# A change to a kernel

A Trainium2 kernel in raw Bass. Each change is traced through the code before it is run; then its result is given, and at the end why.

## The inputs

From the reference program:

~~~python
D_MODEL = 1024
BATCH = 1
SEQ = 256
DEPTH = 2
ATTN_WIDTH = D_MODEL // 2
RNN_WIDTH = D_MODEL - ATTN_WIDTH
DIFF_HEAD_DIM = 64
N_DIFF_HEADS = ATTN_WIDTH // (2 * DIFF_HEAD_DIM)
V_HEAD_DIM = 2 * DIFF_HEAD_DIM
ROT_DIM = DIFF_HEAD_DIM // 4
ROPE_THETA = 500000.0
LRU_BLOCK = 64
N_LRU_BLOCKS = RNN_WIDTH // LRU_BLOCK
CONV_WIDTH = 4
LRU_C = 8.0
D_FF = 4 * D_MODEL
PLE_DIM = 256
Q_BLOCK = 128
EPS = 1e-6
IN_WIDTH = 3 * ATTN_WIDTH + 2 * RNN_WIDTH
DEPTH_2 = 4
N_MIXERS = 3
N_A = (DEPTH_2 + 2) // 3
N_B = (DEPTH_2 + 1) // 3
N_C = DEPTH_2 // 3
N_HEADS = 16
HEAD_DIM = D_MODEL // N_HEADS
D_FF_2 = ((8 * D_MODEL // 3 + 127) // 128) * 128
ROT_DIM_2 = HEAD_DIM // 4
NEG = -1e30
MOBA_BLOCK = 256
MOBA_TOPK = 3
MOBA_Q_CHUNK = 32
MLA_Q_RANK = 384
MLA_KV_RANK = 256
MLA_NOPE = 64
MLA_ROPE = 32
MLA_V = 64
MLA_IN = MLA_Q_RANK + MLA_KV_RANK + MLA_ROPE
_drawn_inputs = setup_inputs
def setup_inputs(seed=0):
    out = dict(first_inputs(seed))
    for name, value in second_inputs(seed + 1).items():
        if name != "x":
            out[name + "_2"] = value
    return out
def setup_inputs(seed=0):
    import zlib
    import numpy as np
    out = dict(_drawn_inputs(seed))
    spreads = {}
    factors = {'lam_q': 3.231,
     'b_gate_a': 8.0,
     'b_gate_x': 8.0,
     'g_ple': 6.744,
     'norm_ffn1_2': 4.065,
     'norm_ffn2_2': 4.866,
     'mla_q_norm_2': 8.0,
     'mla_kv_norm_2': 8.0,
     'final_norm_2': 2.783}
    for name, (base, spread) in spreads.items():
        noise = np.random.default_rng([zlib.crc32(name.encode()), seed]).standard_normal(out[name].shape)
        drawn = base * np.exp(spread * noise) if base else spread * noise
        out[name] = __import__('jax').numpy.asarray(drawn.astype(out[name].dtype))
    for name, factor in factors.items():
        out[name] = (out[name] * factor).astype(out[name].dtype)
    return out
~~~

## The kernel

This version passes the check below. Parts that the changes do not touch are left out, as marked.

~~~python
import math
from contextlib import ExitStack
import numpy as np
import concourse.bass as bass
from concourse import mybir
P = 128
SEQ, D = 256, 1024
TT = SEQ // P
KT = D // P
CH = 2048
RAW, SPLIT = 6, 3
HALF = CH // 2
# ... lines 13 to 17 left out
HEADS, HD = 16, 64
MLA_QR, MLA_KVR, MLA_ROPE = 384, 256, 32
MLA_HD = HD + MLA_ROPE
# ... lines 21 to 27 left out
CHUNKS_MIX_A, CHUNKS_PLE = 14, 5
# ... lines 29 to 34 left out
N_NORMS = 3 * DEPTH_A + 1 + 3 * DEPTH_B + 1
# ... lines 36 to 38 left out
L_CONV, L_CONVB, L_BA, L_BX, L_LAM, L_SUB, L_END = 0, 16, 20, 24, 28, 32, 33
class Signals:
    def __init__(self, known, take):
        self.known, self.take = known, take
        self.sems, self.count, self.marks = {}, {}, {}
    def sem(self, name):
        if name not in self.sems:
            self.sems[name] = self.take(name)
            self.count[name] = 0
        return self.sems[name]
    def sig(self, name, key, by=1):
        sem = self.sem(name)
        self.count[name] += by
        assert (name, key) not in self.marks, (name, key)
        self.marks[name, key] = self.count[name]
        return sem, by
    def when(self, name, key):
        return self.sem(name), 1 if self.known is None else self.known[name, key]
# ... lines 57 to 69 left out
def write(nc, known, stream, x, pT, positions, gains, gains_T, lam_qk, lru_cols, gates, consts, out):
# ... lines 71 to 74 left out
    with ctx:
        def sb(name, shape, dt=f32):
            return ctx.enter_context(nc.sbuf_tensor(name, shape, dt))
        S = Signals(known, lambda name: ctx.enter_context(nc.semaphore(name)))
        sig, when = S.sig, S.when
# ... lines 80 to 86 left out
        big = sb("big", [P, 10256])
# ... lines 88 to 92 left out
        ropeA = sb("ropeA", [P, 2, SEQ])
# ... lines 94 to 103 left out
        def cut(at, *shape):
            n = int(np.prod(shape))
            v = big[:, at:at + n]
            if len(shape) == 2:
                return v.rearrange("p (a b) -> p a b", a=shape[0])
            if len(shape) == 3:
                return v.rearrange("p (a b c) -> p a b c", a=shape[0], b=shape[1])
            return v
        f_act, f_hid, f_gate, f_up, f_bg, f_bu, f_sum = [cut(512 * i, 512) for i in range(7)]
# ... lines 113 to 115 left out
        a_q, a_k = cut(0, 4, SEQ), cut(1024, 4, SEQ)
        a_v = cut(2048, TT, 512)
        a_gr, a_xc, a_r, a_i, a_a, a_th = [cut(3072 + 1024 * i, 4, SEQ) for i in range(6)]
        a_x = cut(9216, 4, SEQ + 3)
        a_bd = xn[:, 0, :].rearrange("p (m f) -> p m f", m=8)
        a_o = cut(5120, TT, 512)
        a_dump = cut(7168, 8, P)
        rb_cos, rb_sin = a_x[:, 0, 3:3 + SEQ], diag
        b_q, b_k, b_v = cut(0, KT, SEQ), cut(2048, KT, SEQ), cut(4096, TT, D)
        s_l, s_w = [[cut(6144 + 1536 * i + 768 * j, 2, CAUSAL) for j in range(2)] for i in range(2)]
        m_q, m_k, m_v = cut(0, HEADS, SEQ), cut(4096, HEADS, SEQ), cut(8192, TT, D)
        p_in = cut(4096, 2, SEQ)
        partner = [gain[:, 512 * j:512 * j + 512] for j in range(2)]
        m_pT = [cut(6144 + 2 * CAUSAL * i, 2, CAUSAL) for i in range(2)]
# ... lines 130 to 154 left out
        def split_lo(dve, c, j=0, i=0):
            k = c + j
            if isinstance(i, int) and k + RAW * i >= N_CHUNKS:
                return
            dve.wait_ge(hi_done, k + 1 + RAW * i)
            dve.tensor_tensor(w_lo[:, k % SPLIT, :], raw[:, k % RAW, :], w_hi[:, k % SPLIT, :],
                              ALU.subtract).then_inc(lo_done, 1)
# ... lines 162 to 277 left out
        def x_high(act, n, b):
            act.wait_ge(*when("transposed", (n, b)))
            for kt in (2 * b, 2 * b + 1):
                last = act.activation(xT[:, kt, 0, :], tb[:, b, (kt % 2) * SEQ:(kt % 2 + 1) * SEQ], ACT.Copy,
                                      scale=gain_T[:, n, kt:kt + 1])
# ... lines 283 to 286 left out
        def factor_act(act, n, kind):
            for t in range(TT):
                h_ready(act, n, t, 0)
                h_ready(act, n, t, 1)
                to = xn[:, t, :] if n != BRIDGE + 1 else cut(4096 + D * t, D)
                act.activation(to, h[:, t, :], ACT.Square, accum_out=ss[:, t:t + 1]).then_inc(*sig("sumsq", (n, t)))
            if n == BRIDGE + 1:
                for t in range(TT):
                    act.wait_ge(*when("gained", t))
                    act.activation(cut(4096 + D * (2 + t), D), xn[:, t, :], ACT.Square,
# ... lines 297 to 308 left out
        def spread(pe, n, to=tb[:, 3, 0:SEQ]):
# ... lines 310 to 315 left out
            dve.tensor_tensor(b, a, a, ALU.mult).then_inc(*sig("own", (key, "sq")))
            dve.wait_ge(*when("own", (key, "sq")))
            dve.tensor_tensor(b, b, mean, ALU.mult).then_inc(*sig("own", (key, "xm")))
            dve.wait_ge(*when("own", (key, "xm")))
            dve.tensor_scalar(b, b, -0.5, 1.5, ALU.mult, ALU.add).then_inc(*sig("own", (key, "nt")))
            dve.wait_ge(*when("own", (key, "nt")))
            dve.tensor_tensor(out_, b, a, ALU.mult).then_inc(*sig("own", (key, "rstd")))
# ... lines 323 to 332 left out
        def factor_dve(dve, n, kind):
# ... lines 334 to 338 left out
                dve.tensor_tensor(r2, first_rstd, first_rstd, ALU.mult).then_inc(*sig("own", "bridge0"))
# ... lines 340 to 342 left out
                dve.tensor_tensor(ss2, ss2, r2, ALU.mult).then_inc(*sig("own", "bridge1"))
# ... lines 344 to 346 left out
                dve.tensor_tensor(rstd, rstd, first_rstd, ALU.mult).then_inc(*sig("own", "bridge2"))
# ... lines 348 to 353 left out
            if kind == "mlp":
                dve.tensor_tensor(row_scale, rstd, rstd, ALU.mult).then_inc(*sig("own", (n, "scale")))
                dve.wait_ge(*when("own", (n, "scale")))
            if kind == "ffn":
                dve.tensor_scalar(row_scale, rstd, 0.5, None, ALU.mult).then_inc(*sig("own", (n, "scale")))
                dve.wait_ge(*when("own", (n, "scale")))
# ... lines 360 to 389 left out
        def residual(dve, n, c_last, scale=None):
            for nn in range(2):
                for t in range(TT):
# ... lines 393 to 399 left out
                    dve.scalar_tensor_tensor(hv, acc[:, 2 * t + nn, :], 1.0 if scale is None else scale[:, t:t + 1], hv,
# ... lines 401 to 478 left out
        def mlp_dve(dve, l, c, n):
# ... lines 480 to 493 left out
            with dve.Fori(0, (PAIRS_A - 1) // 3) as i:
                for j in range(3):
                    split_lo(dve, c, 2 * j + SPLIT, i)
                    hidden(j + 1, 1 + 2 * j, i)
                    split_lo(dve, c, 1 + 2 * j + SPLIT, i)
# ... lines 499 to 558 left out
        def ffn_dve(dve, f, c, n):
# ... lines 560 to 584 left out
            split_lo(dve, c, SPLIT)
            up_sum(0, 1)
            gate(0)
            split_lo(dve, c, 1 + SPLIT)
# ... lines 589 to 593 left out
            def turn(i):
                for j in range(2):
                    gate_sum(j + 1, 2 + 3 * j, i)
                    gate(j + 1, i)
                    split_lo(dve, c, 2 + 3 * j + SPLIT, i)
                    up_sum(j + 1, 3 + 3 * j, i)
                    hidden(j + 1, i)
                    split_lo(dve, c, 3 + 3 * j + SPLIT, i)
                    hidden_lo(j + 1, i)
                    if j == 0 or not (isinstance(i, int) and i == LAST_TURN):
                        split_lo(dve, c, 4 + 3 * j + SPLIT, i)
# ... lines 605 to 643 left out
        def end_act(act):
            def square(t, nn):
                h_ready(act, END, t, nn)
                part = slice(nn * 512, (nn + 1) * 512)
                return act.activation(cut(D * t + 512 * nn, 512), h[:, t, part], ACT.Square,
# ... lines 649 to 652 left out
            act.preload_act_table_set("sqrt_and_others")
# ... lines 654 to 659 left out
            for t in range(TT):
# ... lines 661 to 663 left out
                act.activation(xn[:, t, part], xn[:, t, part], ACT.Copy, scale=e_rstd[:, t:t + 1])\
# ... lines 665 to 689 left out
        def ple_act(act, l, c, n):
# ... lines 691 to 694 left out
            act.preload_act_table_set("sigmoid_and_others")
            act.wait_ge(*when("rstd", n))
            for nn in range(2):
                for t in range(TT):
# ... lines 699 to 702 left out
                    act.activation(xn[:, t, nn * 512:(nn + 1) * 512], acc[:, 2 * t + nn, :], ACT.Sigmoid,
                                   scale=rstd[:, t:t + 1]).then_inc(*sig("gate", (l, t, nn)))
            split_hi(act, c, 3 + SPLIT)
        def ple_dve(dve, l, c, n):
            dve.wait_ge(*when("p_hi", l))
            dve.tensor_tensor(cat[:, 6:8, 1, :], p_in, cat[:, 6:8, 0, :], ALU.subtract).then_inc(*sig("p_lo", l))
            for j in range(3):
                split_lo(dve, c, j + SPLIT)
# ... lines 711 to 719 left out
                    dve.tensor_tensor(g, tb[:, 2 * nn + t, :], g, ALU.mult).then_inc(*sig("own", ("ple", l, t, nn)))
# ... lines 721 to 724 left out
        def heads_out(pe, i, m, v, w):
# ... lines 726 to 728 left out
            o = [acc[HD * u:HD * u + HD, head_bank(g), at:at + SEQ] for u in range(2)]
            for u in range(2):
                hd = 2 * m + u
                pe.matmul(o[u], v[:, 0, hd * HD:(hd + 1) * HD], w(u)[:, 0:SEQ], start=True, stop=True)
            for u in range(2):
                hd = 2 * m + u
                last = pe.matmul(o[u][:, P:SEQ], v[:, 1, hd * HD:(hd + 1) * HD], w(u)[:, SEQ:CAUSAL], start=False,
# ... lines 736 to 773 left out
        def out_dve(dve, n, c):
# ... lines 775 to 781 left out
            split_lo(dve, c, 1 + SPLIT)
# ... lines 783 to 787 left out
        UNITS = KT * 2
        FED = 12
        BLOCKS = [[], [], [], [], [], [], [0, 1, 2, 3], list(range(4, 10)), list(range(10, 18))]
        def plan(turned, per_step, ahead):
            seq = []
            for e in range(3, FED):
                for u in range(UNITS):
                    if turned and u == 4 and (e - 1) % 3 == 0:
                        seq.append(("turn", e - 1))
                    seq.append(("product", e, u))
            first, rest = seq[:ahead], seq[ahead:]
            steps = []
            for p in range(HEADS // 2 + 1):
                units = rest[per_step * p:per_step * (p + 1)] + [("block", k) for k in BLOCKS[p]]
                n = -(-len(units) // 3)
                steps.append([units[0:n], units[n:2 * n], units[2 * n:]])
            return first, steps
        PLAN = {"moba": plan(True, 24, 6), "stick": plan(False, 22, 6)}
# ... lines 806 to 815 left out
        class Feed:
            def __init__(self, pe, kind, i, c, c_out):
                self.pe, self.kind, self.i, self.c, self.c_out = pe, kind, i, c, c_out
                self.first, self.steps = PLAN[kind]
# ... lines 820 to 834 left out
            def product(self, e, u, after=None):
# ... lines 836 to 846 left out
                if u == UNITS - 1:
# ... lines 848 to 862 left out
            def run(self, units):
                for unit in units:
                    if unit[0] != "turn":
                        {"product": self.product, "block": self.block}[unit[0]](*unit[1:])
            def begin(self, n):
                for u in range(UNITS):
                    self.product(0, u, x_ready(self.pe, n))
                for u in range(UNITS):
                    if u == 11:
                        spread(self.pe, n)
                    self.product(1, u)
                self.pe.wait_ge(*when("rb", n))
                for u in range(UNITS):
                    self.product(2, u)
                self.run(self.first)
            def some(self, p, part):
                self.run(self.steps[p][part])
        def shift(act, dst, bank, done):
            for a in range(0, P, HD):
                for to, of in ((a, a + HD // 2), (a + HD // 2, a)):
                    last = act.activation(dst[to:to + HD // 2, :], bank[of:of + HD // 2, :], ACT.Copy)
            last.then_inc(*sig("shifted", done))
        def take_dve(dve, kind, i, c, n, e):
            used(dve, c + e)
            by_rb(dve, two(q_or_k(e)), two(fed_bank(e)), n, e == 0,
                  HD ** -0.5 if (kind, e % 3) == ("stick", 0) else None).then_inc(*sig("taken", (i, e)))
# ... lines 889 to 893 left out
        def turn_tables(dve, i, n):
            dve.wait_ge(*when("rb", n))
            dve.tensor_tensor(ropeA[:, 0, :], rb, cst[:, C_COSM:C_COSM + SEQ], ALU.mult)
            dve.tensor_tensor(ropeA[:, 1, :], rb, cst[:, C_SINM:C_SINM + SEQ], ALU.mult).then_inc(*sig("own", ("tables", "b", i)))
            dve.wait_ge(*when("own", ("tables", "b", i)))
        def turn_dve(dve, i, c, e):
            b, r = two(q_or_k(e)), two(partner[e % 3])
            cos, sin = [ropeA[:, j, :].unsqueeze(1).to_broadcast([P, 2, SEQ]) for j in range(2)]
            dve.wait_ge(*when("shifted", (i, e)))
            dve.tensor_tensor(b, two(fed_bank(e)), cos, ALU.mult).then_inc(*sig("bank_read", (i, e)))
            dve.tensor_tensor(r, r, sin, ALU.mult).then_inc(*sig("own", ("turn", i, e)))
            dve.wait_ge(*when("own", ("turn", i, e)))
            dve.tensor_tensor(b, b, r, ALU.add).then_inc(*sig("turned", (i, e)))
        def v_take(act, i, c, e):
            used(act, c + e)
            g = e // 3
            for t in range(TT):
                last = act.activation(b_v[:, t, g * SEQ:(g + 1) * SEQ], fed_bank(e)[:, t * SEQ:(t + 1) * SEQ], ACT.Copy,
                                      scale=rstd[:, t:t + 1])
            last.then_inc(*sig("v_out", (i, g)))
        def feed_act(act, kind, i, c, c_out, units):
            for unit in units:
                if unit[0] == "product" and unit[2] == UNITS - 1:
# ... lines 917 to 925 left out
        def feed_dve(dve, kind, i, c, c_out, n, units):
            for unit in units:
                if unit[0] == "product" and unit[2] == UNITS - 1:
# ... lines 929 to 932 left out
                    if not (kind == "moba" and unit[1] == FED - 1):
                        split_lo(dve, c, unit[1] + SPLIT)
                if unit[0] == "turn":
                    turn_dve(dve, i, c, unit[1])
                if unit == ("block", 7):
                    split_lo(dve, c_out, SPLIT)
# ... lines 939 to 947 left out
        def qkv_dve(dve, kind, i, c, n):
            if kind == "moba":
                turn_tables(dve, i, n)
                split_lo(dve, c, SPLIT)
                turn_dve(dve, i, c, 0)
                turn_dve(dve, i, c, 1)
            else:
                take_dve(dve, kind, i, c, n, 0)
                split_lo(dve, c, SPLIT)
                take_dve(dve, kind, i, c, n, 1)
            split_lo(dve, c, 1 + SPLIT)
            split_lo(dve, c, 2 + SPLIT)
            feed_dve(dve, kind, i, c, c + FED, n, PLAN[kind][0])
        def of_head(buf):
            return lambda hd: buf[HD * (hd % 2):HD * (hd % 2 + 1), hd // 2, :]
        N_PAIRS = HEADS // 2
        def softmax_pe(pe, i, c_out, n, q, k, v, p_T, feed, qk_ready, v_ready):
            for p in range(N_PAIRS + 1):
                if p < N_PAIRS:
# ... lines 967 to 989 left out
                feed.some(p, 0)
                feed.some(p, 1)
# ... lines 992 to 996 left out
                feed.some(p, 2)
            out_rest(pe, i, c_out, n)
        def softmax_act(act, i, scale, p_T, joined, behind, behind_cat=None):
            for p in range(N_PAIRS + 1):
# ... lines 1001 to 1011 left out
                if p < N_PAIRS:
                    act.wait_ge(*when("top", (i, p)))
                    for u in range(2):
                        hd, dst = 2 * p + u, probs[:, 2 * (p % 2) + u, :]
                        act.activation(dst[:, 0:P], tb[:, u, 0:P], ACT.Exp, bias=nmx[:, hd, 0:1], scale=scale,
                                       accum_out=sm[:, hd, 0:1])
                        last = act.activation(dst[:, P:CAUSAL], tb[:, u, P:CAUSAL], ACT.Exp, bias=nmx[:, hd, 1:2],
                                              scale=scale, accum_out=sm[:, hd, 1:2])
                    last.then_inc(*sig("exps", (i, p)))
                for part in range(3):
                    behind(p, part)
                if p >= 2 and p % 2 == 0:
# ... lines 1024 to 1030 stand in the diff
                    dve.wait_ge(*when("scores", (i, p)))
                    dve.tensor_reduce(mx[:, pair, 0], tb[:, 0:2, 0:P], AX.X, ALU.max)
# ... lines 1033 to 1039 stand in the diff
                    dve.wait_ge(*when("own", ("rs", i, p)))
                    pr = probs[:, 2 * (p % 2):2 * (p % 2) + 2, :]
# ... lines 1042 to 1047 stand in the diff
                    cat_lo(dve, i, p // 2 - 1)
        def moba_p_T(m, u):
            return m_pT[m % 2] if u is None else m_pT[m % 2][:, u, :]
        def moba_pe(pe, i, c, n):
            feed = Feed(pe, "moba", i, c, c + FED)
            feed.begin(n)
            def qk_ready(p):
                if p % 2 == 0:
# ... lines 1056 to 1059 left out
            softmax_pe(pe, i, c + FED, n, of_head(b_q), of_head(b_k), b_v, moba_p_T, feed, qk_ready, v_ready)
        def moba_act(act, i, c, n):
            qkv_act(act, "moba", i, c, n)
            steps = PLAN["moba"][1]
            softmax_act(act, i, HD ** -0.5, moba_p_T, True,
                        lambda p, part: feed_act(act, "moba", i, c, c + FED, steps[p][part]))
            out_act(act, c + FED)
        def moba_dve(dve, i, c, n):
            qkv_dve(dve, "moba", i, c, n)
            steps = PLAN["moba"][1]
            def behind(p, part):
# ... lines 1071 to 1077 stand in the diff
        def stick_pe(pe, i, c, n):
            feed = Feed(pe, "stick", i, c, c + FED)
            feed.begin(n)
            q, k = of_head(b_q), of_head(b_k)
            for p in range(N_PAIRS + 1):
                if p < N_PAIRS:
                    if p % 2 == 0:
                        pe.wait_ge(*when("taken", (i, 3 * (p // 2) + 1)))
# ... lines 1086 to 1095 left out
                feed.some(p, 0)
# ... lines 1097 to 1110 left out
                feed.some(p, 1)
# ... lines 1112 to 1117 left out
                feed.some(p, 2)
            out_rest(pe, i, c + FED, n)
        def stick_act(act, i, c, n):
            qkv_act(act, "stick", i, c, n)
            steps = PLAN["stick"][1]
            def behind(p, part):
                feed_act(act, "stick", i, c, c + FED, steps[p][part])
            act.preload_act_table_set("natural_log_exp_and_others")
            for p in range(N_PAIRS + 1):
                if p < N_PAIRS:
# ... lines 1128 to 1133 left out
                    act.activation(e, e, ACT.Exp, scale=-1.0).then_inc(*sig("own_act", ("e", i, p)))
                    act.wait_ge(*when("own_act", ("e", i, p)))
                    act.activation(e, e, ACT.Ln, bias=1.0).then_inc(*sig("soft", (i, p)))
                behind(p, 0)
# ... lines 1138 to 1143 left out
                if p < N_PAIRS:
                    act.wait_ge(*when("keeps", (i, p)))
                    act.activation(keep_hi[:, :, :], s_l[p % 2], ACT.Copy).then_inc(*sig("keeps_hi", (i, p)))
                behind(p, 1)
                behind(p, 2)
# ... lines 1149 to 1151 left out
        def stick_dve(dve, i, c, n):
            qkv_dve(dve, "stick", i, c, n)
            steps = PLAN["stick"][1]
            def behind(p, part):
                feed_dve(dve, "stick", i, c, c + FED, n, steps[p][part])
            own_keys = strict.unsqueeze(1).unsqueeze(1).to_broadcast([P, 2, 2, P])
            for p in range(N_PAIRS + 1):
                if p < N_PAIRS:
# ... lines 1160 to 1163 left out
                    dve.scalar_tensor_tensor(L, z_banks(p), 0.0, e, ALU.max, ALU.add).then_inc(*sig("own", ("l", i, p)))
# ... lines 1165 to 1167 left out
                behind(p, 0)
                if p < N_PAIRS:
                    dve.wait_ge(*when("keeps_hi", (i, p)))
                    dve.tensor_tensor(keep_lo, L, keep_hi[:, :, :], ALU.subtract).then_inc(*sig("keeps_lo", (i, p)))
                behind(p, 1)
                behind(p, 2)
# ... lines 1174 to 1181 left out
        sq_kv, sq_q, kv_s = cut(2048, 512), cut(2560, 768), cut(3328, 512)
        lat_diag = cut(3840, SEQ)
        kr_buf = cut(9728, SEQ)
        kv_rb = flat_xn[:, 0:SEQ]
        turn_q, turn_k = ropeA[:, 0, :], cst[:, C_TURN:C_TURN + SEQ]
        LAT_FIRST = [("k", 0, 0), ("k", 0, 1), ("v", 0, 0), ("v", 0, 1), ("q", 0), ("q", 1)]
# ... lines 1188 to 1197 left out
        LAT_UNITS = [u for u in LAT_FIRST + [u for step in LAT_STEPS for part in step for u in part] if u[0] != "block"]
        LAT_BANK = {}
        for k_, unit in enumerate(LAT_UNITS):
            LAT_BANK[unit] = (3, 2, 0, 3, 2, 0)[k_] if k_ < len(LAT_FIRST) else (2, 0)[(k_ - len(LAT_FIRST)) % 2]
# ... lines 1202 to 1214 left out
        class LatFeed(Feed):
# ... lines 1216 to 1219 left out
            def run(self, units):
                for unit in units:
                    if unit[0] == "block":
                        self.block(unit[1])
                        continue
                    before = LAT_BEFORE[unit]
                    if before is not None:
                        lat_free(self.pe, self.i, before)
                    elif LAT_BANK[unit] == 0:
                        self.pe.wait_ge(*when("kr_in", self.i))
                        self.pe.wait_ge(*when("q_lo", (self.i, 0)))
                        self.pe.wait_ge(*when("lat_sq", (self.i, 1)))
                    {"q": self.q, "k": self.k, "v": self.v}[unit[0]](unit, *unit[1:])
            def some(self, p, part):
                self.run(LAT_STEPS[p][part])
# ... lines 1235 to 1282 left out
        def lat_act(act, i, c, units):
            for unit in units:
                if unit[0] == "q" and unit[1] in (2, 5):
                    split_hi(act, c, UP_Q[Q_ENDS[unit[1]]] + SPLIT)
                if unit[0] == "k":
# ... lines 1288 to 1290 left out
                    for u in range(2):
                        last = act.activation(m_k[0:HD, at_ + u:at_ + u + 3:2, :], two(lat_bank(unit)[HD * u:HD * u + HD, :]), ACT.Copy)
# ... lines 1293 to 1311 left out
        def lat_dve(dve, i, c, units):
            for unit in units:
                if unit[0] == "q":
                    lat_take(dve, i, c, unit[1])
                    if unit[1] in (2, 5):
                        split_lo(dve, c, UP_Q[Q_ENDS[unit[1]]] + SPLIT)
                if unit[0] == "v" and unit[2] == 1:
                    split_lo(dve, c, UP_KV[unit[1]] + SPLIT)
# ... lines 1320 to 1332 left out
        def mla_pe(pe, i, c, n):
# ... lines 1334 to 1339 left out
            for u, _ in enumerate(columns_by_steps(pe, c + 2, lambda f: acc[:, 1, f * SEQ:(f + 1) * SEQ], 2, KT, SEQ)):
                if u == 1:
                    lat_spread(pe, i, 0)
                if u == 8:
                    pe.wait_ge(*when("rb", n))
                    pe.wait_ge(*when("kr_terms", i))
                    pe.matmul(tb[:, 3, 0:SEQ], fold, kr_buf, start=True, stop=True).then_inc(*sig("kr_sum", i))
# ... lines 1347 to 1355 stand in the diff
                    pe.wait_ge(*when("k_taken", (i, p // 4, p % 4 // 2)))
                if p % 4 == 0:
                    pe.wait_ge(*when("k_rope", (i, p // 4)))
            def v_ready(m):
                if m % 4 == 0:
                    pe.wait_ge(*when("v_out", (i, m // 4, 1)))
            softmax_pe(pe, i, c + W_O, n, lambda hd: m_q[:, hd, :], lambda hd: m_k[:, hd, :], m_v,
                       lambda m, u: l_pT[u], feed, qk_ready, v_ready)
        def mla_act(act, i, c, n):
# ... lines 1365 to 1367 left out
            def q_hi(j, src):
                act.activation(q_T[:, j, 0, :], src, ACT.Copy, scale=gain_T[:, N_NORMS, 2 + j:3 + j])
# ... lines 1370 to 1380 left out
            for j in range(2):
                act.activation(kv_T[:, j, 0, :], kv_s[:, j * SEQ:(j + 1) * SEQ], ACT.Copy,
                               scale=gain_T[:, N_NORMS, j:j + 1]).then_inc(*sig("kv_hi", (i, j)))
# ... lines 1384 to 1388 left out
            lat_act(act, i, c, LAT_FIRST[0:1])
            root(1)
            lat_act(act, i, c, LAT_FIRST[1:2])
            split_hi(act, c, 2 + SPLIT)
            lat_act(act, i, c, LAT_FIRST[2:])
# ... lines 1394 to 1397 left out
        def mla_dve(dve, i, c, n):
# ... lines 1399 to 1403 left out
                dve.tensor_tensor(raw_ss, tb[:, k, 0:2], rstd2, ALU.mult).then_inc(*sig("own", ("lat_ss", i, k)))
# ... lines 1405 to 1407 left out
                dve.tensor_tensor(rk, s8[5][:, two_], rstd, ALU.mult).then_inc(*sig("own", ("lat_rk", i, k)))
# ... lines 1409 to 1416 left out
            dve.tensor_tensor(rstd2, rstd, rstd, ALU.mult).then_inc(*sig("own", ("rstd2", i)))
            dve.wait_ge(*when("own", ("rstd2", i)))
            stats(0)
            split_lo(dve, c, SPLIT)
# ... lines 1421 to 1435 left out
            split_lo(dve, c, 1 + SPLIT)
# ... lines 1437 to 1442 left out
            split_lo(dve, c, 2 + SPLIT)
            dve.wait_ge(*when("tables", i))
            lat_dve(dve, i, c, LAT_FIRST[4:])
            lat_dve(dve, i, c, LAT_FIRST[2:4])
            def behind(p, part):
                if (p, part) in ((5, 0), (7, 0)):
                    split_lo(dve, c, (UP_Q[2] if p == 5 else W_O) + SPLIT)
                if part == 1:
                    lat_dve(dve, i, c, LAT_STEPS[p][0] + LAT_STEPS[p][1])
            softmax_dve(dve, i, MLA_HD ** -0.5,
                        behind)
            out_dve(dve, n, c + W_O)
        X0, X1, G0, Q0, K0, G1, Q1, K1, V0, V1, Y0, Y1, O0, O1 = range(CHUNKS_MIX_A)
        A_DST = {X0: a_x, X1: a_x, G0: a_gr, G1: a_gr, Q0: a_q, Q1: a_q, K0: a_k, K1: a_k}
        A_BANK = {X0: tb[:, 0, :], X1: tb[:, 1, :], G0: tb[:, 2, :], Q0: tb[:, 3, :], K0: acc[:, 0, :], G1: acc[:, 1, :],
# ... lines 1458 to 1469 left out
        def mix_a_pe(pe, l, c, n):
            def product(j, between={}, after=None):
# ... lines 1472 to 1483 left out
            def scores(hd):
                q, k = [[b[HD * u:HD * u + HD, hd, :] for u in range(2)] for b in (a_q, a_k)]
# ... lines 1486 to 1524 left out
            product(X0, after=x_ready(pe, n))
            product(X1, {8: lambda: spread(pe, n)} if l == 0 else {}, after=second_half if l == 0 else None)
            product(G0, {2: lambda: spread(pe, n)} if l else {})
            pe.wait_ge(*when("rb", n))
            product(Q0)
            if l == 0:
                pe.wait_ge(*when("const_in", 0))
            product(K0, {7: lambda: rotate(Q0)})
# ... lines 1533 to 1539 left out
            rotate(K0)
            product(G1)
# ... lines 1542 to 1544 left out
            pe.wait_ge(*when("turned", ("a", l, Q0)))
            pe.wait_ge(*when("turned", ("a", l, K0)))
            scores(0)
            product(Q1)
            pe.wait_ge(*when("exps", ("a", l, 0)))
            scores(1)
            pe.wait_ge(*when("a_taken", (l, G0)))
            turn_weights(0)
            pe.wait_ge(*when("a_taken", (l, G1)))
            product(K1, {3: lambda: rotate(Q1)})
# ... lines 1555 to 1577 left out
        def mix_a_act(act, l, c, n):
# ... lines 1579 to 1582 left out
            def exps(hd):
# ... lines 1584 to 1586 left out
                for u in range(2):
                    m, dst = 2 * hd + u, probs[:, 2 * (hd % 2) + u, :]
                    act.activation(dst[:, 0:P], tb[:, u, 0:P], ACT.Exp, bias=nmx[:, m, 0:1], scale=HD ** -0.5,
                                   accum_out=sm[:, m, 0:1])
                    last = act.activation(dst[:, P:CAUSAL], tb[:, u, P:CAUSAL], ACT.Exp, bias=nmx[:, m, 1:2],
                                          scale=HD ** -0.5, accum_out=sm[:, m, 1:2])
# ... lines 1593 to 1598 left out
            def values(j):
                used(act, c + j)
                g = j - V0
                for t in range(TT):
                    last = act.activation(a_v[:, t, g * SEQ:(g + 1) * SEQ], A_BANK[j][:, t * SEQ:(t + 1) * SEQ], ACT.Copy,
                                          scale=rstd[:, t:t + 1])
# ... lines 1605 to 1615 left out
            def cat_high(g):
                act.wait_ge(*when("o_T", (l, g)))
                act.activation(cat[:, 2 * g:2 * g + 2, 0, :], two(tb[:, g, :]), ACT.Copy, scale=par[:, L_SUB:L_END])\
                   .then_inc(*sig("cat_hi", ("a", l, g)))
            def first_tap(t):
                act.wait_ge(*when("a_taken", (l, X0 if t < 2 else X1)))
                act.activation(a_xc[:, t, :], a_x[:, t, 0:SEQ], ACT.Identity, bias=par[:, L_CONVB + t:L_CONVB + t + 1],
                               scale=par[:, L_CONV + t:L_CONV + t + 1]).then_inc(*sig("tap", (l, t)))
            if l:
                split_hi(act, c, X0 + SPLIT)
            spread_act(act, n, "mix_a")
            if l == 0:
                split_hi(act, c, X1 + SPLIT)
# ... lines 1629 to 1635 stand in the diff
                split_hi(act, c, X1 + SPLIT)
# ... lines 1637 to 1642 stand in the diff
            for t in range(4):
                act.activation(a_r[:, t, :], r_bank(t), ACT.Sigmoid,
                               bias=par[:, L_BA + t:L_BA + t + 1]).then_inc(*sig("own_act", ("r", l, t)))
            act.wait_ge(*when("gates", (l, 1)))
            for t in range(4):
                last = act.activation(a_i[:, t, :], i_bank(t), ACT.Sigmoid, bias=par[:, L_BX + t:L_BX + t + 1])
            last.then_inc(*sig("gate_sig", l))
            act.wait_ge(*when("own_act", ("r", l, 3)))
            act.wait_ge(*when("factors", 0))
            for t in range(4):
                act.activation(a_a[:, t, :], a_r[:, t, :], ACT.Exp, scale=sp8n[:, 4 * l + t:4 * l + t + 1])
                last = act.activation(a_th[:, t, :], a_r[:, t, :], ACT.Tanh, scale=sp8[:, 4 * l + t:4 * l + t + 1])
# ... lines 1655 to 1662 left out
            act.wait_ge(*when("a_taken", (l, G0)))
# ... lines 1664 to 1693 left out
        def mix_a_dve(dve, l, c, n):
            par = lru_par[:, l, :]
            def take(j):
                used(dve, c + j)
                by_rb(dve, a_dst(j), two(A_BANK[j]), n, j == X0).then_inc(*sig("a_taken", (l, j)))
# ... lines 1699 to 1713 left out
            def stats(hd):
# ... lines 1715 to 1717 left out
                dve.tensor_reduce(mx[:, pair, 1], tb[:, 0:2, P:CAUSAL], AX.X, ALU.max).then_inc(*sig("own", ("mx", "a", l, hd)))
                dve.wait_ge(*when("own", ("mx", "a", l, hd)))
                dve.tensor_scalar(nmx[:, pair, :], mx[:, pair, :], -(HD ** -0.5), None, ALU.mult).then_inc(*sig("top", ("a", l, hd)))
# ... lines 1721 to 1754 left out
            if l:
                split_lo(dve, c, X0 + SPLIT)
            take(X0)
            take(X1)
            conv(0)
            conv(1)
            split_lo(dve, c, X1 + SPLIT)
            conv(2)
            conv(3)
            if l == 0:
                dve.wait_ge(*when("const_in", 0))
                dve.tensor_copy(bfc[:, 0, :], ident)
# ... lines 1767 to 1782 stand in the diff
            stats(0)
            dve.wait_ge(*when("decay", l))
            dve.scalar_tensor_tensor(a_th[:, :, :], a_r[:, :, :], 1.0, a_th[:, :, :], ALU.add, ALU.mult).then_inc(*sig("lru_m", l))
            if l == 0:
                dve.wait_ge(*when("factors", 0))
            weights(0)
            split_lo(dve, c, G1 + SPLIT)
# ... lines 1790 to 1792 left out
            dve.tensor_tensor(a_i[:, :, :], a_i[:, :, :], a_th[:, :, :], ALU.mult).then_inc(*sig("own", ("b", l)))
# ... lines 1794 to 1800 left out
            split_lo(dve, c, Q1 + SPLIT)
            take_head(0)
            split_lo(dve, c, K1 + SPLIT)
# ... lines 1804 to 1817 left out
            split_lo(dve, c, V0 + SPLIT)
            weights(3)
            sub_mean(0)
            split_lo(dve, c, V1 + SPLIT)
            take_head(2)
            sub_norm(0)
            take_head(3)
            split_lo(dve, c, Y0 + SPLIT)
            cat_low(0)
            sub_mean(1)
            sub_norm(1)
            cat_low(1)
# ... lines 1830 to 1844 stand in the diff
                steps[0] += 1
                ins.then_inc(*sig("own_pool", (part, steps[0])))
                pool.wait_ge(*when("own_pool", (part, steps[0])))
            return own
        def start_dots(pool):
            own = in_turn(pool, "dots")
            pool.wait_ge(*when("cols_in", 0))
            pool.wait_ge(*when("lam_in", 0))
            pool.wait_ge(*when("gain_T_in", 0))
            prod = cut(512, 256)
            own(pool.tensor_tensor(prod, cut(0, 256), cut(256, 256), ALU.mult))
            terms, n_ = prod.rearrange("p (a d) -> p a d", a=4), HD // 2
            while n_ > 1:
                own(pool.tensor_tensor(terms[:, :, 0:n_], terms[:, :, 0:n_], terms[:, :, n_:2 * n_], ALU.add))
                n_ //= 2
            pool.tensor_tensor(dots.unsqueeze(2), terms[:, :, 0:1], terms[:, :, 1:2], ALU.add).then_inc(*sig("dots", 0))
            lam_of = lru_par[:, :, L_LAM:L_SUB]
            over, under = [t8.rearrange("p (l t) -> p l t", l=2) for t8 in (t8a, t8b)]
            own(pool.tensor_scalar(over, lam_of, 0.0, None, ALU.max))
            own(pool.tensor_scalar(under, lam_of, 0.0, None, ALU.min))
            pool.tensor_tensor(t8a, t8a, t8b, ALU.subtract).then_inc(*sig("lam_abs", 0))
# ... lines 1866 to 1880 left out
        def start_angles(pool):
# ... lines 1882 to 1884 left out
            ang, turns, angc, tmp = cut(1024, SEQ), cut(1280, SEQ), cut(1536, SEQ), cut(1792, SEQ)
            own(pool.tensor_copy(ang, ropeA[:, 1, :].bitcast(mybir.dt.int32)))
# ... lines 1887 to 1900 left out
            pool.tensor_scalar(angc, tmp, -1.0, math.pi / 2, ALU.mult, ALU.add).then_inc(*sig("angle", 0))
# ... lines 1902 to 1906 left out
        hi_done, lo_done, chunk_used = S.sem("hi_done"), S.sem("lo_done"), S.sem("chunk_used")
# ... lines 1908 to 1934 left out
                    sp.wait_ge(*when("end_half", 0))
                sp.dma_start(out[t * P:(t + 1) * P, :], xn[:, t, :]).then_inc(*sig("stored", t, 16))
            sp.wait_ge(*when("stored", TT - 1))
        @block.gpsimd
        def _(pool):
            pool.memset(a_x[:, :, 0:3], 0.0).then_inc(*sig("zeroed", "x"))
            pool.wait_ge(*when("half_in", 0))
            pool.dma_start(ropeA[:, 1, :].bitcast(mybir.dt.int32), positions.partition_broadcast(P)).then_inc(*sig("places_in", 0, 16))
            pool.wait_ge(raw_full[1], 16)
            pool.dma_start(lru_par[:, :, :], lru_cols).then_inc(*sig("cols_in", 0, 16))
            pool.dma_start(cut(0, 512), lam_qk.partition_broadcast(P)).then_inc(*sig("lam_in", 0, 16))
            start_angles(pool)
            start_dots(pool)
            for kind, l, c, n in PHASES:
                if kind == "mix_a":
                    pool.wait_ge(*when("sumsq", (n, 1)))
                    pool.dma_start(a_bd, gates[l, :, :]).then_inc(*sig("gates_in", l, 16))
                    if l == 0:
                        start_factors(pool)
                if n == BRIDGE + 1:
                    pool.wait_ge(*when("gain_in", BRIDGE))
# ... lines 1956 to 1963 left out
                if kind == "ple":
                    pool.wait_ge(*when("h_new", (n - 1, 1, 1)))
                    pool.dma_start(p_in, pT[l, :, :, :]).then_inc(*sig("p_in", l, 16))
                    if l == DEPTH_A - 1:
                        pool.dma_start(gain[:, :], gains[0, :].partition_broadcast(P)).then_inc(*sig("gain_in", BRIDGE, 16))
                if kind == "mla":
                    pool.wait_ge(*when("kr_done", l))
                    for g in range(2):
                        pool.tensor_copy(m_k[HD:P, 8 * g:8 * g + 8, :],
                                         kr_buf[HD:P, :].unsqueeze(1).to_broadcast([P - HD, 8, SEQ]))\
                            .then_inc(*sig("k_rope", (l, g)))
                    pool.wait_ge(*when("h_new", (n + 1, 1, 1)))
                    pool.dma_start(gain[:, :], gains[1, :].partition_broadcast(P)).then_inc(*sig("gain_in", N_NORMS - 1, 16))
# ... lines 1977 to 1990 left out
        def _(act):
            act.dma_start(cst[:, 0:C_ROT], consts[:, 0:C_ROT]).then_inc(*sig("ident_in", 0, 16))
            act.dma_start(gain_T[:, :, :], gains_T).then_inc(*sig("gain_T_in", 0, 16))
            act.preload_act_table_set("sqrt_and_others")
# ... lines 1995 to 2023 left out
        def _(dve):
            dve.memset(warm, 0.0).then_inc(*sig("warm", 0))
            last_kind = None
            for kind, l, c, n in PHASES:
                if n == 0:
# ... lines 2029 to 2041 left out
                    split_lo(dve, 2)
                    split_lo(dve, 3)
                elif kind != "end":
                    norm_dve(dve, n, last_kind)
                    if last_kind not in ("ffn", "mlp"):
                        split_lo(dve, c, -2 + SPLIT)
                    else:
                        dve.wait_ge(lo_done, c - 1 + SPLIT)
                    if kind != "mlp":
                        split_lo(dve, c, -1 + SPLIT)
                if kind == "mlp":
                    split_lo(dve, c, -1 + SPLIT)
# ... lines 2054 to 2067 left out
def constants():
# ... lines 2069 to 2071 left out
    half_ = HD // 8
    for h0 in (0, HD):
# ... lines 2074 to 2077 left out
    c[:, C_FOLD:C_FOLD + P] = (k >= HD) & (m >= HD) & (k % MLA_ROPE == m % MLA_ROPE)
# ... lines 2079 to 2084 left out
    r = HD // 4
# ... lines 2086 to 2088 left out
    for f in (0, HD):
        for half_ in range(2):
            c[f + half_ * (r // 2):f + (half_ + 1) * (r // 2), C_FREQ] = inv
            rows_ = slice(f + half_ * (HD // 2), f + half_ * (HD // 2) + r // 2)
# ... lines 2093 to 2096 left out
    c[:HD, C_TURN:C_TURN + SEQ] = 1.0
    c[HD:, C_TURN:C_TURN + SEQ] = np.concatenate([np.cos(ang), np.cos(ang), -np.sin(ang), np.sin(ang)])
# ... lines 2099 to 2103 left out
def partners_apart(w):
    at, half_ = np.arange(HD), HD // 8
    at[half_:2 * half_], at[HD // 2:HD // 2 + half_] = at[HD // 2:HD // 2 + half_].copy(), at[half_:2 * half_].copy()
    return w.reshape(w.shape[0], -1, HD)[:, :, at].reshape(w.shape)
# ... lines 2108 to 2112 left out
def lay_stream(a):
# ... lines 2114 to 2131 left out
    for i in range(DEPTH_B):
        swiglu("ffn1", i)
        kind = MIXERS[i]
        if kind == "mla":
# ... lines 2136 to 2141 left out
            uq = np.concatenate([uq, uq[..., HD:][..., swap]], -1).transpose(1, 2, 0, 3).reshape(P, 3, CH)
            up_q = [uq[:, j] for j in range(3)]
            ukv = a["mla_w_ukv_2"][0].reshape(MLA_KVR, HEADS, 2, HD).transpose(0, 2, 1, 3)
# ... lines 2145 to 2160 left out
def lay_out(a):
# ... lines 2162 to 2170 left out
    for l in range(DEPTH_A):
# ... lines 2172 to 2175 left out
        for m, name in enumerate(("w_gate_a", "w_gate_x")):
            for g in range(8):
                o = HD * (g % 2)
                bd[o:o + HD, 4 * m + g // 2, o:o + HD] = a[name][l][g]
        gates.append(bd.reshape(P, 8 * P))
    p = a["p"][:, 0]
    return {
# ... lines 2183 to 2188 left out
        "lam_qk": np.concatenate([a["lam_q"].reshape(-1), a["lam_k"].reshape(-1)]),
# ... lines 2190 to 2193 left out
def kernel(**inputs):
    import concourse.bacc as bacc
    from concourse.bass_utils import run_bass_kernel_spmd as run
# ... lines 2197 to 2204 left out
    r = run(nc, [{"in_" + k: v for k, v in arrays.items()}], core_ids=[0])
    return r.results[0]["out"].reshape(1, SEQ, D)
~~~

## The check

Each version is built for the chip and then run in the instruction-level simulator with its race detector on. The run must end, and the outputs must be finite and agree with the reference within bounds. A version can fail by a data race, a semaphore race, a deadlock, NaN or inf, wrong values, a read of memory that it has not written, or a refusal by the build. The simulator fills memory that was never written with NaN and refuses most reads of bytes that still belong to an earlier tile. The race detector takes semaphore waits and drains, with what follows from them, as order. Queue order serves between TensorE's matmuls and transposes, except in the row-tile case below; on another engine it does not order a compute instruction's write after an earlier compute instruction's read, whatever the distance. It also counts as data races, when nothing orders them, two engines on one PSUM bank and 32-partition quadrant, reads included; two matmuls from different row tiles of one tiling mode into one bank and quadrant; and two Pool instructions in which different Q7 cores both read or both write the same 16 partitions, the cores being counted from each operand's start partition. A wait on an engine's compute instruction covers its earlier compute instructions. Most reads of SBUF or PSUM bytes last written under another tensor's name are refused, padding included.

## Change 1, to the kernel above

~~~diff
--- before.py
+++ after.py
@@ -1024,7 +1024,7 @@
                     cat_hi(act, i, p // 2 - 1)
                     if behind_cat is not None:
                         behind_cat(p)
-        def softmax_dve(dve, i, scale, behind):
+        def softmax_dve(dve, i, scale, behind, weights_first=()):
             for p in range(N_PAIRS + 1):
                 if p < N_PAIRS:
                     pair = slice(2 * p, 2 * p + 2)
@@ -1033,7 +1033,8 @@
                     dve.tensor_reduce(mx[:, pair, 1], tb[:, 0:2, P:CAUSAL], AX.X, ALU.max).then_inc(*sig("own", ("mx", i, p)))
                     dve.wait_ge(*when("own", ("mx", i, p)))
                     dve.tensor_scalar(nmx[:, pair, :], mx[:, pair, :], -scale, None, ALU.mult).then_inc(*sig("top", (i, p)))
-                behind(p, 0)
+                if p not in weights_first:
+                    behind(p, 0)
                 if p < N_PAIRS:
                     dve.wait_ge(*when("exps", (i, p)))
                     dve.reciprocal(rs[:, pair, :], sm[:, pair, :]).then_inc(*sig("own", ("rs", i, p)))
@@ -1042,6 +1043,8 @@
                     dve.tensor_tensor(pr[:, :, 0:P], pr[:, :, 0:P], rs[:, pair, 0:1].to_broadcast([P, 2, P]), ALU.mult)
                     dve.tensor_tensor(pr[:, :, P:CAUSAL], pr[:, :, P:CAUSAL], rs[:, pair, 1:2].to_broadcast([P, 2, SEQ]),
                                       ALU.mult).then_inc(*sig("weights", (i, p)))
+                if p in weights_first:
+                    behind(p, 0)
                 behind(p, 1)
                 behind(p, 2)
                 if p >= 2 and p % 2 == 0:
@@ -1071,7 +1074,9 @@
                 if (p, part) == (6, 1):
                     split_lo(dve, c, FED - 1 + SPLIT)
                 feed_dve(dve, "moba", i, c, c + FED, n, steps[p][part])
-            softmax_dve(dve, i, HD ** -0.5, behind)
+            key_turns = [p for p in range(N_PAIRS) if any(u[0] == "product" and u[2] == UNITS - 1 and u[1] % 3 == 1
+                                                          for u in steps[p][0])]
+            softmax_dve(dve, i, HD ** -0.5, behind, key_turns)
             out_dve(dve, n, c + FED)
         def z_banks(p):
             return tb[:, 2 * (p % 2):2 * (p % 2) + 2, 0:CAUSAL]
@@ -1347,9 +1352,9 @@
             feed = LatFeed(pe, i, c)
             feed.run(LAT_FIRST[0:1])
             lat_sum(pe, i, 1, [sq_q[:, j * SEQ:(j + 1) * SEQ] for j in range(3)])
-            feed.run(LAT_FIRST[1:5])
+            feed.run(LAT_FIRST[1:4])
             lat_spread(pe, i, 1)
-            feed.run(LAT_FIRST[5:])
+            feed.run(LAT_FIRST[4:])
             def qk_ready(p):
                 pe.wait_ge(*when("pair_taken", (i, p)))
                 if p % 2 == 0:
@@ -1629,7 +1634,6 @@
                 act.wait_ge(*when("cols_in", 0))
                 for t in range(4):
                     first_tap(t)
-                start_act(act)
             else:
                 for t in range(4):
                     first_tap(t)
@@ -1637,6 +1641,8 @@
             split_hi(act, c, G0 + SPLIT)
             raw_copy(Q0)
             split_hi(act, c, Q0 + SPLIT)
+            if l == 0:
+                start_act(act)
             raw_copy(K0)
             split_hi(act, c, K0 + SPLIT)
             act.wait_ge(*when("gates", (l, 0)))
@@ -1767,16 +1773,23 @@
                 dve.tensor_copy(tri_r[:, :], tri)
                 dve.tensor_copy(bfc[:, 1, :], cst[:, C_CAUSNEG:C_CAUSNEG + P])
                 dve.tensor_copy(bfc[:, 2, :], cst[:, C_STRNEG:C_STRNEG + P]).then_inc(*sig("masks", 0))
+                take(G0)
+                split_lo(dve, c, G0 + SPLIT)
+                split_lo(dve, c, Q0 + SPLIT)
                 dve.wait_ge(*when("sines", 0))
             dve.tensor_tensor(rb_cos, rb, ropeA[:, 0, :], ALU.mult)
             dve.tensor_tensor(rb_sin, rb, ropeA[:, 1, :], ALU.mult).then_inc(*sig("own", ("tables", l)))
             dve.wait_ge(*when("own", ("tables", l)))
-            take(G0)
-            split_lo(dve, c, G0 + SPLIT)
+            if l:
+                take(G0)
+                split_lo(dve, c, G0 + SPLIT)
             turn(Q0)
-            split_lo(dve, c, Q0 + SPLIT)
-            split_lo(dve, c, K0 + SPLIT)
+            if l:
+                split_lo(dve, c, Q0 + SPLIT)
+                split_lo(dve, c, K0 + SPLIT)
             turn(K0)
+            if l == 0:
+                split_lo(dve, c, K0 + SPLIT)
             dve.wait_ge(*when("gate_sig", l))
             dve.tensor_tensor(a_i[:, :, :], a_i[:, :, :], a_xc[:, :, :], ALU.mult).then_inc(*sig("own", ("ix", l)))
             take(G1)
@@ -1830,15 +1843,16 @@
             split_lo(dve, c, Y1 + SPLIT)
             residual(dve, n, c + O1)
         def start_act(act):
+            act.wait_ge(*when("angle", 0))
+            act.activation(ropeA[:, 1, :], cut(1024, SEQ), ACT.Sin)
+            act.activation(ropeA[:, 0, :], cut(1536, SEQ), ACT.Sin).then_inc(*sig("sines", 0))
+            act.preload_act_table_set("natural_log_exp_and_others")
             act.wait_ge(*when("dots", 0))
             act.activation(dexp, dots, ACT.Exp).then_inc(*sig("dexp", 0))
             act.wait_ge(*when("lam_abs", 0))
             act.activation(t8b, t8a, ACT.Exp, scale=-1.0).then_inc(*sig("own_act", "st0"))
             act.wait_ge(*when("own_act", "st0"))
             act.activation(t8b, t8b, ACT.Ln, bias=1.0).then_inc(*sig("lam_ln", 0))
-            act.wait_ge(*when("angle", 0))
-            act.activation(ropeA[:, 1, :], cut(1024, SEQ), ACT.Sin)
-            act.activation(ropeA[:, 0, :], cut(1536, SEQ), ACT.Sin).then_inc(*sig("sines", 0))
         def in_turn(pool, part):
             steps = [0]
             def own(ins):
~~~

### Trace

1. The hunks in order.
 - `softmax_dve` gains `weights_first`. For listed p, `behind(p, 0)` runs after the weights are written.
 - `moba_dve` builds `key_turns` and passes it.
 - `mla_pe`: `lat_spread(pe, i, 1)` moves ahead of unit ("q", 0).
 - `mix_a_act`, l == 0: `start_act` moves from after `first_tap` to after `raw_copy(Q0)` and `split_hi(act, c, Q0 + SPLIT)`, just before `raw_copy(K0)`.
 - `mix_a_dve`, l == 0: `take(G0)` and two `split_lo` calls move ahead of `wait_ge(*when("sines", 0))`, and the K0 split moves after `turn(K0)`.
 - `start_act`: the two Sins come first, then a table preload, then the waits on "dots" and "lam_abs".

2. Which steps does `key_turns` name? In the moba plan, turns for e-1 = 3, 6, 9 are inserted at e = 4, 7, 10. The last product (u = 15) of e = 4, 7, 10 stands at sequence index 32, 81, 130. Less the 6 units ahead, that is 26, 75, 124. At 24 per step these are p = 1, 3, 5 at offsets 2, 3, 4. With n = 8 (7 at p = 5), all lie in part 0, so `key_turns` = [1, 3, 5].

3. Can DVE block at "exps" (i, 1) while ACT needs `behind(1, 0)`? ACT emits the exps of p before its own `behind(p, part)`. It needs "top" (i, p), which DVE signals before either position. ACT's earlier work is `behind(0, ·)`, fed by PE steps of p = 0, and DVE has already served those. PE's scores of p precede `feed.some(p, 0)`. Pair 2 needs e = 3 and 4, and DVE still finishes e = 4 within p = 1. No cycle shows. The `split_lo` calls keep their relative order, since parts 1 and 2 still follow part 0. The weights touch `probs`, `rs` and `sm`; the feed touches `b_q`, `b_k`, `gain` halves and `w_lo`. These are disjoint.

4. `lat_spread(pe, i, 1)`: `LAT_FIRST[1:4]` is ("k",0,1), ("v",0,0), ("v",0,1). `LAT_FIRST[4:]` is ("q",0), ("q",1). All units still run once in order, so `LAT_BANK` is unchanged: 3, 2, 0, 3, 2, 0. ACT reaches `root(1)` after only ("k",0,0), which PE has already produced, and `lat_sum` 1 precedes, so the spread's input does not depend on ("q",0). The spread's bank and waits are left out, and nothing printed turns this into a fault.

5. `mix_a_dve` splits at l == 0. Chunks are X0..K0 = 0..4. `split_lo(G0 + SPLIT)` handles 5 and `split_lo(Q0 + SPLIT)` handles 6. Can DVE wait for ever on `hi_done` for 6? ACT issues that high split before `start_act`, after `raw_copy(Q0)`, which needs only PE's product of Q0, and the low half of that chunk was made in the start. The counter order 5, 6, 7 on `lo_done` is kept. `take(G0)` writes inside `a_gr`, 3072 to 4096 of `big`, clear of the angles at 1024 to 2048 and of the lambda area at 0 to 768. `rb` was already waited on by the earlier take of X0. This part closes.

6. Angles against `a_k` (1024 to 2048). ACT's Sins read `cut(1024, SEQ)` and `cut(1536, SEQ)`. If `raw_copy(K0)` writes `a_k`, a write after a read on ACT's own queue needs a wait. It has one: `act.wait_ge(*when("own_act", "st0"))` comes after the Sins and covers them. DVE's `turn(K0)` comes later than "sines". Closed.

7. Lambda area against `a_q` (0 to 1024). Pool's program is `lam_in` into `cut(0, 512)`, then `start_angles(pool)`, then `start_dots(pool)`. The last reads `cut(0, 256)` and `cut(256, 256)`, writes `prod = cut(512, 256)`, folds it repeatedly, and signals "dots". `a_q = cut(0, 4, SEQ)` is the same memory. Who orders the first writes of `a_q` after this?

8. Before the change, ACT waited for "dots" in `start_act` ahead of `raw_copy(Q0)`. "sines" was signalled after that wait, so DVE's `wait_ge(*when("sines", 0))` carried "dots" as well. Both protections held for `turn(Q0)`.

9. After the change, "sines" follows only `act.wait_ge(*when("angle", 0))`. "angle" is signalled in `start_angles`, which Pool runs before `start_dots`. A wait on it covers earlier Pool compute instructions, not later ones. So "sines" says nothing about the dots.

10. DVE then runs `turn(Q0)`, whose result goes to `a_q`: `A_DST` maps Q0 there, and `scores` reads `a_q` after "turned" Q0. The body of `turn` is left out. Its inputs are Q0's copy from ACT, the rotation of that copy by PE and the two tables. The rotation runs inside `product(K0, {7: lambda: rotate(Q0)})`, which depends on Q0's copy from ACT, issued before `start_act`. The `raw_copy` body is left out too. If it writes `a_q`, it races even earlier. "dots" is awaited only later on ACT's queue.

11. Does another edge carry the dots? `hi_done` for chunk 6 precedes `start_act`. "masks" and "const_in" concern constants, whose issue is not printed. "gates_in" is issued by Pool after `start_dots`, but the gate products appear to belong to the omitted lines after `product(K0)`, too late for `rotate(Q0)` inside it. "cols_in" and "zeroed" are issued before the dots. `turn(K0)` is behind "dots" because `raw_copy(K0)` follows `start_act`, but Q0's copy, which `turn(Q0)` takes in, comes before it. No printed line closes the gap.

12. The overlap is real in bytes: Pool reads and writes columns 0 to 767 on all partitions, and the Q0 result covers 0 to 1023. The Trainium skill's architecture page says engines run in parallel and synchronise only through semaphores, so early arrival of the lambda data does not count as order.

13. `start_act` otherwise: the values are unchanged. "dexp" and "lam_ln" come later, while `start_factors` and the later waits on "factors" follow them, so there is no cycle. The added preload selects a set holding exp and ln.

14. Weighing: the feed reorder, the MLA move and the splits hold. The lost "dots" order ahead of the Q0 writes into columns 0 to 1023 is a race that a happens-before detector reports whatever the timing. Only an unseen wait could close it. The forecast is a data race between Pool's `start_dots` and the writer of `a_q` for Q0.

Verdict before the run: it fails with a data race (chance of passing: 17 in 100).

### Result

The version failed with a data race.

~~~text
RaceCondition: Single-core race (core 0)
WRITE(big) without proper synchronization with prior op WRITE(big) that updates lam_in to 16, but this WRITE only waited on lam_in >= 0. The prior op is SDMA packets on SWDGE queue 0 (qPoolDynamic) engines 0,1,2,3,4,5,6,7,8,9,10,11,12,13,14,15 (#2 on engine 0).
Prior Instruction I-144 :  PL DMACopy out=[dt.float32@big_set:[[10256, 128], [1, 512]]] in=[dt.float32@in_lam_qk_set:[[0, 128], [1, 512]]] queue=qPoolDynamic mode=Copy oob_is_err=True cce_op=AluOpType.bypass single_packet=False ant_dge_precooked=False  update:S[lam_in]+=16
Current Instruction I-11026 : ACT Activation wait:S[chunk_used]>=4 out=[dt.float32@big_set:[[10256, 128], [1, 512]]] in=[dt.float32@tb_set+1536:[[2048, 128], [1, 512]], 0, 1, 0] func=ActivationFunctionType.Copy  update:S[a_raw]++1
~~~

## Trying a fix

Steps 8 to 11 found it. The current instruction, reading `tb` at 1536 after `chunk_used` >= 4, is `raw_copy(Q0)`, the earlier writer suspected in step 10. The prior one is the `lam_in` DMA. Moving `start_act` removed its "dots" wait; restored there, it covers the DMA and Pool's later use.

~~~diff
--- before.py
+++ after.py
@@ -1640,4 +1640,6 @@
                 split_hi(act, c, X1 + SPLIT)
             split_hi(act, c, G0 + SPLIT)
+            if l == 0:
+                act.wait_ge(*when("dots", 0))
             raw_copy(Q0)
             split_hi(act, c, Q0 + SPLIT)
~~~

"dots" is signalled after Pool waited for `lam_in` and did its multiply and folds, so the copy and the later `turn(Q0)` follow every use of columns 0 to 767. Pool's path to "dots" needs nothing from the moved `start_act`, and the old order waited for it even earlier, so no deadlock is expected. The remaining risk is a fault the first one hid, chiefly the bank of the moved `lat_spread`, whose body is left out. Chance of passing: 77 in 100.

The patched version passed the check.

The run confirms that the "dots" wait removes the race and that no hidden fault fails the check; the patched version was not run on a chip. It cures the fault. It gives up part of the change: ACT passes "dots" before `start_act`, so the Sins again follow the dots. Of "every use of columns 0 to 767", only Pool's lambda work is shown, and "needs nothing" rests partly on lines left out of `start_angles`.

## Why change 1 failed

A write must be ordered after the DMA's write to the same bytes, by a semaphore wait or a drain that covers the DMA, or by what follows from them. The message asks for that order as "proper synchronization". In the original kernel, ACT's wait on "dots", reached before Q0's copy, covered the lambda load.

A chip would be exposed too: the Trainium skill's architecture page calls unsynchronised access to one memory a real hazard. A late DMA would overwrite queries, or the dots would read queries as lambdas. That damage was not run.

The trace in hindsight. The forecast was right. Steps 7 to 10 decided it. Step 10 rested on the omitted `raw_copy` and put `turn(Q0)` on DVE first; the result settles that ACT's copy is the reported writer, the case it held as "it races even earlier". Step 12 is false in "the Q0 result covers 0 to 1023", repeated in step 14: the message prints `[1, 512]` with no offset on `big`, so the copy covers columns 0 to 511. It thus overlaps the lambda DMA but not `prod` at 512 to 767. Step 14 names `start_dots` as the other party; the reported one is the DMA itself. Steps 4 and 5 also lean on left-out lines; the patched version adds one wait ahead of the Q0 copy that step 5 examined, leaves the rest of that code unchanged, and passed. Step 11 leans on left-out lines too; the message bears it out for the lambda DMA, since the detector found no order from it to ACT's copy.

To carry over. When a block with semaphore waits moves later on an engine's queue, list every buffer that the instructions now ahead of it read or write, and those that other engines use after a signal from them. Then check whether those waits were what ordered a DMA's or another engine's use of the same bytes.
